# A change to a kernel

A Trainium2 kernel in raw Bass. Each change is traced through the code before it is run; then its result is given, and at the end why.

## The inputs

From the reference program:

~~~python
D_MODEL = 1024
BATCH = 1
SEQ = 256
DEPTH = 2
GRID_W = 64
ROPE_THETA = 10000.0
Q_BLOCK = 128
EPS = 1e-6
PLE_DIM = 256
MLA_HEADS = 8
MLA_Q_LORA = 256
MLA_KV_LORA = 128
MLA_NOPE = 64
MLA_ROPE = 32
MLA_V = 64
GLA_HEADS = 4
GLA_DK = 64
GLA_DV = 128
GLA_GATE_RANK = 16
GLA_GATE_NORM = 16.0
GLA_CHUNK = 64
GQA_HEADS = 16
GQA_KV_HEADS = 4
GQA_HEAD_DIM = 64
N_EXPERTS = 16
EC_CAPACITY_FACTOR = 2
EXPERT_FF = 1024
D_MIX = MLA_HEADS * MLA_V + GLA_HEADS * GLA_DV
EVEN_SPLITS = (MLA_Q_LORA, MLA_KV_LORA, MLA_ROPE,
               GLA_HEADS * GLA_DK, GLA_HEADS * GLA_DK, GLA_HEADS * GLA_DV,
               2 * GLA_GATE_RANK, GLA_HEADS * GLA_DV)
ODD_SPLITS = (GQA_HEADS * GQA_HEAD_DIM, GQA_KV_HEADS * GQA_HEAD_DIM, GQA_KV_HEADS * GQA_HEAD_DIM)
N_EVEN = (DEPTH + 1) // 2
N_ODD = DEPTH // 2
DEEPNORM_ALPHA = (2.0 * DEPTH) ** 0.25
DEEPNORM_BETA = (8.0 * DEPTH) ** -0.25
HEAD_DIM = 64
RET_HEADS = (3 * D_MODEL // 8) // HEAD_DIM
RET_CHUNK = 256
MOBA_TOPK = 3
def setup_inputs(seed=0):
    out = dict(first_inputs(seed))
    for name, value in second_inputs(seed + 1).items():
        if name != "x":
            out[name + "_2"] = value
    return out
def setup_inputs(seed=0):
    import zlib
    import numpy as np
    out = dict(_drawn_inputs(seed))
    spreads = {}
    factors = {'mla_q_norm': 8.0,
     'mla_kv_norm': 8.0,
     'gla_gate_w_fwd': 3.378,
     'gla_gate_b_fwd': 6.922,
     'gla_gate_w_bwd': 3.218,
     'gla_gate_b_bwd': 6.989,
     'gla_norm': 8.0,
     'gqa_q_norm': 8.0,
     'gqa_k_norm': 8.0,
     'ple_gate_b': 8.0,
     'ffn1_norm_2': 3.975,
     'conv_b_2': 2.946,
     'conv_ln_g_2': 28.35,
     'conv_ln_b_2': 26.001,
     'ffn2_norm_2': 5.069,
     'final_norm_2': 7.46,
     'mix_norm_2': 3.729}
    for name, (base, spread) in spreads.items():
        noise = np.random.default_rng([zlib.crc32(name.encode()), seed]).standard_normal(out[name].shape)
        drawn = base * np.exp(spread * noise) if base else spread * noise
        out[name] = __import__('jax').numpy.asarray(drawn.astype(out[name].dtype))
    for name, factor in factors.items():
        out[name] = (out[name] * factor).astype(out[name].dtype)
    return out
~~~

## The kernel

This version passes the check below. Parts that the changes do not touch are left out, as marked.

~~~python
import concourse.bass as bass
import concourse.mybir as mybir
import numpy as np
from concourse.alu_op_type import AluOpType as ALU
F32 = mybir.dt.float32
BF16 = mybir.dt.bfloat16
I32 = mybir.dt.int32
F32R = mybir.dt.float32r
ACT = mybir.ActivationFunctionType
AX = mybir.AxisListType.X
P = 128
SEQ = 256
TILES = SEQ // P
D = 1024
DC = D // P
# ... lines 16 to 22 left out
GLA_HEADS, DK, DV, RANK, CHUNK = 4, 64, 128, 16, 64
N_CHUNKS = SEQ // CHUNK
GLA_WIDTH = GLA_HEADS * DK
# ... lines 26 to 40 left out
EXPERTS, FF, PLE_DIM = 16, 1024, 256
# ... lines 42 to 47 left out
RET_HEADS, MOBA_HEADS, CONV_W, KERNEL = 6, 6, 256, 31
RW, MW = RET_HEADS * HD, MOBA_HEADS * HD
IN_2 = 4 * RW + 3 * MW + 2 * CONV_W
# ... lines 51 to 61 left out
    half = rot_dim // 2
# ... lines 63 to 90 left out
        self.sem = nc.alloc_semaphore(name)
        self.base = 0
    def at(self, n):
        return self.base + n
# ... lines 95 to 98 left out
        self.sem = nc.alloc_semaphore(name)
# ... lines 100 to 104 left out
class WeightStream:
    def __init__(self, nc, ring):
# ... lines 107 to 111 left out
        self.issued = self.taken = 0
# ... lines 113 to 118 left out
    def take(self, n):
        self.taken += n
        return self.taken - n
# ... lines 122 to 126 left out
    def issue(self, sp, upto=None):
        for u in range(self.issued, min(self.taken + WEIGHT_SLOTS, len(self.units)) if upto is None else upto):
# ... lines 129 to 134 left out
def columns_of(w, n0, width):
    return w[:, n0:n0 + width].rearrange("(c p) n -> p c n", p=P)
def plan_weights(nc, stream, t):
    def matrix(w, n, leading=0, units=None):
# ... lines 139 to 141 left out
        for n0, width in units:
            def loads(slot, n0, width=width, w=w):
                rows = w.shape[0] // P
                dst = slot[:, 0:rows * width].rearrange("p (c n) -> p c n", c=rows)
                return [(dst, columns_of(w, n0, width))]
# ... lines 147 to 168 left out
        stream.aside.append([part(None, 1)[0][1] for part in parts[0:ASIDE]])
# ... lines 170 to 197 left out
    for layer in range(DEPTH):
        ffn(1, layer)
        matrix(t["w_in_2"][layer], IN_2, units=MIX_UNITS)
# ... lines 201 to 204 left out
def build_program(nc, t, out):
    address = {}
    def sb(name, *dims, dtype=F32):
        made = nc.alloc_sbuf_tensor(name, [P, *dims], dtype)
        address[name] = nc.sbuf_base - int(np.prod(dims)) * (2 if dtype == BF16 else 4)
        return made
# ... lines 211 to 235 left out
    x_hi, x_lo = x_both[:, 0, :, :], x_both[:, 1, :, :]
    gate_parts = over("gate_hi", "mix_cols", 0, DC, SEQ), over("gate_lo", "arena", GATE_LOW_AT, DC, SEQ)
# ... lines 238 to 240 left out
    PLE_IN_AT, NORM_ROWS_AT, REST_AT, LOOP_AT, ONE_HOT_AT, RANKS_AT, ROUTER_AT, SQUARES_AT = (
# ... lines 242 to 247 left out
    router_hi, router_lo = (over(f"router_{part}", "arena", ROUTER_AT + i * DC * EXPERTS, DC, EXPERTS)
                            for i, part in enumerate(("hi", "lo")))
    one_hot = over("one_hot", "arena", ONE_HOT_AT, TILES, EXPERTS * CAP)
    up_hi, up_lo = over("up_hi", "arena", 0, 2, 2, DC, P), over("up_lo", "arena", 4096, 2, 2, DC, P)
    down_hi, down_lo = over("down_hi", "arena", 8192, 2, D), over("down_lo", "arena", 10240, 2, D)
    hid_hi, hid_lo = over("hid_hi", "arena", 12288, 2, SEQ), over("hid_lo", "arena", 12800, 2, SEQ)
    ps = nc.alloc_psum_tensor("psum", [P, 8, BANK], F32)
    signals = {}
    def signal(name):
        if name not in signals:
            signals[name] = Signal(nc, name)
        return signals[name]
    dve_chain, act_chain, pool_chain = (Chain(nc, n) for n in ("dve_chain", "act_chain", "pool_chain"))
    stream = WeightStream(nc, ring)
# ... lines 262 to 267 left out
        def __init__(self, at=0):
# ... lines 269 to 311 left out
    SPARE_BANK = 7
    def idle_products(pe, n, bank=SPARE_BANK):
        for _ in range(n):
            pe.matmul(ps[:, bank, :], zeros_bf[:, 0:P], zeros_bf[:, :], start=True, stop=True)
    AFTER_EXPERTS = (0, 1, 6, 7)
    columns_made, gains_loaded = signal("columns_made"), signal("gains_loaded")
    x_written = signal("x_tiles_written")
    def column_steps(src, high, low, gain=None, rows_ready=None, idle=(0, 0, 0), before_turns=None,
                     spare_bank_free=None, banks=(0, 1, 2, 3), idle_bank=SPARE_BANK):
        turned, kept = signal("columns_turned"), signal("columns_high_kept")
        def place(c, a):
            bank, at = (c // 2, c % 2) if gain is None else (2 * (c // 4) + c % 2, c // 2 % 2)
            return ps[:, banks[bank], at * SEQ + a * P:at * SEQ + (a + 1) * P]
        def chunk(c):
            return ps[:, banks[2 * (c // 4) + c % 2], c // 2 % 2 * SEQ:(c // 2 % 2 + 1) * SEQ]
# ... lines 327 to 356 left out
        def keep_high(act, wanted=range(DC)):
            if gain is None:
                for b in range(DC // 2):
                    act.wait_ge(turned.sem, turned.at(b + 1))
                    act.copy(high[:, 2 * b:2 * b + 2, :],
                             ps[:, banks[b], :].rearrange("p (c q) -> p c q", c=2)).then_inc(kept.sem, 2)
                return
            act.wait_ge(gains_loaded.sem, gains_loaded.at(16))
            for c in wanted:
# ... lines 366 to 368 left out
                act.activation(high[:, c, :], chunk(c), ACT.Copy, scale=gain[:, c:c + 1]).then_inc(kept.sem, 1)
        def keep_low(dve, wanted=range(DC)):
            if gain is None:
                for b in range(DC // 2):
                    dve.wait_ge(kept.sem, kept.at(2 * b + 2))
                    both = slice(2 * b, 2 * b + 2)
                    dve.tensor_tensor(low[:, both, :], ps[:, banks[b], :].rearrange("p (c q) -> p c q", c=2),
                                      high[:, both, :].bitcast(F32), ALU.subtract).then_inc(columns_made.sem, 2)
                return
            for c in wanted:
                dve.wait_ge(kept.sem, kept.at(c + 1))
                dve.scalar_tensor_tensor(out=low[:, c, :], in0=chunk(c), scalar=gain[:, c:c + 1],
                                         in1=high[:, c, :].bitcast(F32), op0=ALU.mult,
                                         op1=ALU.subtract).then_inc(columns_made.sem, 1)
        return turn, keep_high, keep_low
    by_chunks_made = [False]
    def close_columns(by_chunks=False):
        signal("columns_turned").advance(DC // 2), signal("columns_high_kept").advance(DC)
        columns_made.advance(DC)
        by_chunks_made[0] = by_chunks
    def columns_ready(engine, c=DC - 1):
# ... lines 390 to 395 stand in the diff
        turn, keep_high, keep_low = column_steps(src, high, low, rows_ready=rows_ready, idle=idle,
                                                 before_turns=before_turns, spare_bank_free=spare_bank_free, banks=banks,
                                                 idle_bank=idle_bank)
        @block.sync
        def _(sp):
            load(sp)
        @block.tensor
# ... lines 403 to 410 left out
                first_high(act)
        @block.vector
        def _(dve):
            if first_low is not None:
                first_low(dve)
            keep_low(dve)
        close_columns()
    class PartedProducts:
        def __init__(self, first, n, x_high, x_low, banks, parts=w_parts, freed=None,
                     x_made=None, tile_done=None, columns=None, after=None, halves_first=False):
            self.first, self.n, self.x_high, self.x_low, self.banks, self.freed = first, n, x_high, x_low, banks, freed
            self.w_hi, self.w_lo = parts
            self.x_made, self.tile_done = x_made, tile_done
            self.columns, self.closed = columns, False
            self.after = after
            self.units = -(-n // BANK) if columns is None else len(columns)
            self.order = ([(i, half) for half in range(2) for i in range(self.units)] if halves_first else
                          [(i, half) for i in range(self.units) for half in range(2)])
            self.high, self.low, self.done = (signal(s) for s in ("weights_high_kept", "weights_low_kept",
                                                                  "half_products_done"))
        def at(self, s, n):
            earlier = 0 if self.after is None or self.after.closed else self.after.units
            return s.at((1 if s is self.low else 2) * earlier + n)
        def width(self, i):
            return min(BANK, self.n - i * BANK) if self.columns is None else self.columns[i][1]
        def raw(self, i, half):
            n = DC // 2 * self.width(i)
            return stream.slot(self.first + i)[:, half * n:(half + 1) * n]
        def part_high(self, act, i, half):
# ... lines 440 to 445 left out
            act.copy(self.w_hi[:, k % 2, 0:src.shape[-1]], src).then_inc(self.high.sem, 1)
        def part_low(self, dve, i, half):
            k, src = self.order.index((i, half)), self.raw(i, half)
            dve.wait_ge(self.high.sem, self.at(self.high, k + 1))
# ... lines 450 to 453 left out
        def products(self, pe, i, only=None, between=None, between_tile=TILES - 1):
            width = self.width(i)
            for half in (range(2) if only is None else (only,)):
                place = self.order.index((i, half))
                high, low = (w[:, place % 2, 0:DC // 2 * width].rearrange("p (c n) -> p c n", c=DC // 2) for w in
                             (self.w_hi, self.w_lo))
                for w_part, x_parts in ((high, (self.x_high, self.x_low)), (low, (self.x_high,))):
                    if w_part is high:
                        pe.wait_ge(self.high.sem, self.at(self.high, place + 1))
                        if i == 0 and self.x_made is not None:
                            pe.wait_ge(self.x_made.sem, self.x_made.at(half + 1))
                    elif half == 0:
# ... lines 466 to 471 stand in the diff
                        earlier = [j for j in range(k) if self.banks[j % len(self.banks)] == bank]
                        if self.freed is not None and half == 0 and w_part is high and earlier:
                            pe.wait_ge(self.freed.sem, self.freed.at(earlier[-1] + 1))
                        for c in range(DC // 2):
                            cc = half * DC // 2 + c
                            if i == a == 0 and self.x_made is None and w_part is high:
                                columns_ready(pe, cc)
                            for x_part in x_parts:
                                last = pe.matmul(ps[:, bank, 0:width],
                                                 x_part[:, cc, a * P:(a + 1) * P], w_part[:, c, :],
                                                 start=cc == 0 and w_part is high and x_part is self.x_high,
                                                 stop=cc == DC - 1 and w_part is low)
                        if w_part is high and a == between_tile and between is not None:
                            between(pe)
                        if self.tile_done is not None and (i, half, a) == (self.units - 1, 1, 0) and w_part is low:
                            last.then_inc(self.tile_done.sem, 1)
                last.then_inc(self.done.sem, 1)
        def wait(self, engine, i):
            engine.wait_ge(self.done.sem, self.at(self.done, self.order.index((i, 1)) + 1))
        def close(self):
            self.closed = True
            self.high.advance(2 * self.units), self.low.advance(self.units), self.done.advance(2 * self.units)
    def projection(n, banks=(4, 5, 6, 7, 0, 1, 2, 3)):
        return PartedProducts(stream.taken, n, x_hi, x_lo, banks, freed=signal("projection_kept"))
    def project(block, job, dst, leading=0, extra=None, activated=None, more_loads=None):
        n, units, banks, freed = job.n, job.units, job.banks, job.freed
        stream.take(units)
        extra, activated = extra or {}, activated or {}
        nothing = lambda engine, k: None
        @block.sync
        def _(sp):
            stream.issue(sp)
            if more_loads is not None:
# ... lines 505 to 511 left out
        def _(act):
            def keep(i):
                job.wait(act, i)
                n0 = i * BANK - leading if i * BANK >= leading else n - leading + i * BANK
                for a in range(TILES):
                    bank = ps[:, banks[(TILES * i + a) % len(banks)], 0:job.width(i)]
                    split, function = activated.get(n0, (0, None))
                    if function is None:
                        last = act.copy(dst[:, a, n0:n0 + job.width(i)], bank)
                    else:
                        act.copy(dst[:, a, n0:n0 + split], bank[:, 0:split])
                        last = act.activation(dst[:, a, n0 + split:n0 + job.width(i)], bank[:, split:], function)
                    last.then_inc(freed.sem, 1)
# ... lines 525 to 541 left out
        freed.advance(units * TILES)
# ... lines 543 to 546 left out
    def rotate(engine, first, second, cos, sin, scratch, chain=dve_chain):
# ... lines 548 to 584 left out
    def part_mix(dve, half):
        chunks = slice(half * DC // 2, (half + 1) * DC // 2)
        dve_chain.link(dve, dve.tensor_copy(x_hi[:, chunks, :], mix_cols[:, chunks, :]))
        dve.tensor_tensor(mix_lo[:, chunks, :], mix_cols[:, chunks, :], x_hi[:, chunks, :].bitcast(F32),
# ... lines 589 to 601 left out
    def mix_out_norm(block, layer, attended=None, begun=None):
        wanted, got, first_tile = (signal(s) for s in ("root_wanted", "root_ready", "first_tile_summed"))
        job = begun or PartedProducts(stream.take(2), D, x_hi, mix_lo, range(4), x_made=signal("mix_parts_made"),
                                      tile_done=first_tile)
# ... lines 606 to 610 left out
        def _(sp):
            sp.wait_ge(job.x_made.sem, job.x_made.at(2))
# ... lines 613 to 638 left out
        def _(dve):
# ... lines 640 to 647 left out
            for h in range(2):
                cols = slice(h * BANK, (h + 1) * BANK)
                for a in range(TILES):
# ... lines 651 to 654 left out
                    dve_chain.link(dve, dve.scalar_tensor_tensor(out=y[:, a, cols], in0=x[:, a, cols], scalar=ALPHA,
                                                                 in1=ps[:, job.banks[2 * h + a], :], op0=ALU.mult, op1=ALU.add))
# ... lines 657 to 664 left out
        for s in (job.x_made, wanted, got, first_tile):
# ... lines 666 to 672 left out
        nothing = lambda engine, step: None
        on_tensor, on_vector, on_scalar = ((beside.tensor, beside.vector, beside.scalar) if beside else
                                           (nothing, nothing, nothing))
        scores, norm, turned, kept, summed, stored = (signal(s) for s in (
            "scores_ready", "probs_ready", "probs_turned", "turned_kept", "values_summed", "values_kept"))
# ... lines 678 to 826 left out
    def even_mixer(block):
# ... lines 828 to 837 left out
        width, pairs = GLA_WIDTH, GLA_HEADS // 2
        gate_w = mem.take(2 * width)
# ... lines 840 to 850 left out
        job = PartedProducts(first, EVEN_IN, x_hi, x_lo, (0, 1, 2, 3), freed=signal("projection_kept"), columns=EVEN_UNITS)
# ... lines 852 to 871 left out
        squared, rooted, turned, taken, up_ready, up_kept, k_pe, qk_made, qk_turned, qk_placed = (signal(s) for s in (
# ... lines 873 to 887 left out
        kept = job.freed
        small_scale = MLA_QK ** -0.5
        quarter = MLA_HEADS * MLA_QK // 2
        def load(sp):
# ... lines 892 to 902 left out
            load_params(sp, (gate_w[0:RANK, 0:width], t["gla_gate_w_fwd"][0]),
                        (gate_w[RANK:2 * RANK, width:], t["gla_gate_w_bwd"][0]),
                        (gate_w[2 * RANK:2 * RANK + 1, 0:width], t["gla_gate_b_fwd"]),
                        (gate_w[2 * RANK:2 * RANK + 1, width:], t["gla_gate_b_bwd"]),
# ... lines 907 to 910 left out
        to_columns(block, x, x_hi, x_lo, job.first_high, load, idle=(10, 0, 12))
        out_job = PartedProducts(stream.take(2), D, x_hi, mix_lo, (0, 1, 4, 5), x_made=signal("mix_parts_made"),
                                 tile_done=signal("first_tile_summed"), after=job, halves_first=True)
# ... lines 914 to 996 left out
        def keep_latents(act):
# ... lines 998 to 1002 left out
            last.then_inc(taken.sem, 1)
        def up_products(pe, a):
            if a == 0:
                pe.wait_ge(taken.sem, taken.at(1))
# ... lines 1007 to 1103 left out
        def sum_decays(pe):
            pe.wait_ge(log_made.sem, log_made.at(1))
            pe.wait_ge(kept.sem, kept.at(3 * TILES))
            for d in range(2):
                for pr in range(pairs):
                    for a in range(TILES):
                        last = pe.matmul(ps[:, d, pr * SEQ + a * P:pr * SEQ + (a + 1) * P],
                                         log_a[:, a, d * width + pr * P:d * width + (pr + 1) * P],
# ... lines 1112 to 1114 left out
            for a in range(TILES):
                for d in range(2):
                    last = pe.matmul(ps[:, 6 + a, d * width:(d + 1) * width], chunk_masks[:, 2 + d, :],
                                     log_a[:, a, d * width:(d + 1) * width], start=True, stop=True)
# ... lines 1119 to 1132 left out
        def tail_keys(dve):
            dve.wait_ge(exps.sem, exps.at(4))
            dve.wait_ge(kept.sem, kept.at(4 * TILES))
            for a in range(TILES):
                for d in range(2):
                    last = dve.tensor_tensor(tail[:, a, d, :], tail[:, a, d, :], h[:, a, O_GK:O_GK + width], ALU.mult)
# ... lines 1139 to 1165 left out
        def chunk_scores(pe, d):
# ... lines 1167 to 1171 left out
            for pr in range(pairs):
                for a in range(TILES):
                    for hh in range(2):
                        half = slice(hh * DK, (hh + 1) * DK)
                        last = pe.matmul(ps[:, hh, (2 * pr + a) * P:(2 * pr + a + 1) * P],
# ... lines 1177 to 1179 left out
        def mask_scores(dve, d):
            dve.wait_ge(atts.sem, atts.at(d + 1))
            mask = chunk_masks[:, d:d + 1, :].broadcast_to([P, 4, P])
            for hh in range(2):
                src = ps[:, hh, :].rearrange("p (i l) -> p i l", i=4)
                last = dve.tensor_tensor((att if d == 0 else att_back)[:, hh], src, mask, ALU.mult)
                last.then_inc(masked.sem, 1)
        def add_scores(dve):
            dve.wait_ge(masked.sem, masked.at(4))
            for hh in range(2):
                dve.tensor_tensor(att[:, hh], att[:, hh], att_back[:, hh], ALU.add).then_inc(masked.sem, 1)
# ... lines 1191 to 1193 left out
        for par, bank in ((1, 0), (0, 4)):
# ... lines 1195 to 1231 left out
        def inner_products(pe, a):
# ... lines 1233 to 1237 left out
            for hd in range(GLA_HEADS):
                pr, hh = hd // 2, hd % 2
                pe.matmul(out_block(a, hd), att[:, hh, 2 * pr + a, :], h[:, a, O_GV + hd * DV:O_GV + (hd + 1) * DV],
                          start=pr == 0, stop=False, skip_group_check=True)
        def carried_products(pe, a):
            pe.wait_ge(states.sem, states.at(1))
            for hd in range(GLA_HEADS):
                pr, hh = hd // 2, hd % 2
# ... lines 1246 to 1434 left out
        for s, n in ((squared, 2 * TILES), (rooted, 1), (turned, 1), (taken, 1), (up_ready, TILES), (up_kept, TILES),
# ... lines 1436 to 1476 left out
    def odd_mixer(block):
# ... lines 1478 to 1491 left out
        kept = job.freed
# ... lines 1493 to 1497 left out
        to_columns(block, x, x_hi, x_lo, lambda act: None, load, rows_ready=tile_ready, idle=(18, 6, 0),
                   banks=AFTER_EXPERTS, idle_bank=4)
# ... lines 1500 to 1681 left out
        half = lambda i: slice(i % 2 * HD, i % 2 * HD + HD)
# ... lines 1683 to 1691 left out
    def experts(block, layer, next_high, next_low=None):
# ... lines 1693 to 1717 left out
        left = mem.take(SEQ)
# ... lines 1719 to 1728 left out
        gate_hi, gate_lo = gate_parts
# ... lines 1730 to 1732 left out
        ple_v, ple_vk = signal("ple_values_ready"), signal("ple_values_kept")
        ple_unit = stream.take(1)
        ple_banks = [SPARE_BANK, 6, 4, 5]
# ... lines 1736 to 1748 left out
        def keep_ple(act, i):
# ... lines 1750 to 1754 left out
            act.copy(rest[:, a, h * BANK:(h + 1) * BANK], ps[:, ple_banks[i], :]).then_inc(ple_vk.sem, 1)
# ... lines 1756 to 1764 left out
        def before_columns(act):
            act.wait_ge(routers_loaded.sem, 16 * DEPTH)
            act.wait_ge(mixed.sem, mixed.at(0))
            act.copy(router_hi[:, :, :], router).then_inc(router_high.sem, 1)
# ... lines 1769 to 1778 left out
        to_columns(block, x, gate_hi, gate_lo, before_columns, load,
                   rows_ready=tile_ready, cast_first=True, idle=(0, 2, 0), before_turns=ple_products,
                   spare_bank_free=lambda pe: pe.wait_ge(ple_vk.sem, ple_vk.at(1)))
# ... lines 1782 to 1787 left out
        logits, affs, turned, ranked, turned_back, hot, gathered, kept, four, spread_s = (signal(s) for s in (
            "logits_ready", "affinities_ready", "affinities_turned", "slots_ranked", "slots_turned", "one_hot_ready",
            "tokens_gathered", "gathered_kept", "four_hot_ready", "one_hot_turned"))
        logit_rows, logit_kept = signal("logit_rows_ready"), signal("logit_rows_kept")
# ... lines 1792 to 1806 left out
        QUARTERS = 4
        def quarter_places(k):
            high, low = gate_quarters[k % 2]
            return high, low, [v.rearrange("p (c n) -> p c n", c=2) for v in (high, low)]
# ... lines 1811 to 1814 left out
        def more_zeros(pe, n):
            for _ in range(n):
                pe.matmul(ps[:, 0, :], zeros_bf[:, 0:P], zeros_bf[:, :], start=False, stop=False, skip_group_check=True)
# ... lines 1818 to 1834 left out
        def down(pe, slot_unit, arrival, at, zeros=0):
# ... lines 1836 to 1855 left out
        def scatter(pe, at, back=back_now, partial=partial):
            pe.wait_ge(back_set.sem, at(back_set, 1))
            for h, part in enumerate((part_0, part_1)):
                pe.wait_ge(part.sem, at(part, 1))
                for a in range(TILES):
                    last = pe.matmul(ps[:, 2 * a + h, :], back[:, a * P:(a + 1) * P],
                                     partial[:, h * BANK:(h + 1) * BANK], start=False, stop=False,
                                     skip_group_check=True)
                last.then_inc(scattered.sem, 1)
        column_turned, column_high = signal("columns_turned"), signal("columns_high_kept")
# ... lines 1866 to 1877 left out
        def keep_columns(act):
            for b in range(DC // 2):
                act.wait_ge(column_turned.sem, column_turned.at(b + 1))
                act.copy(gate_hi[:, 2 * b:2 * b + 2, :], column_bank(b)).then_inc(column_high.sem, 2)
        def keep_low_columns(dve):
            for b in range(DC // 2):
                both = slice(2 * b, 2 * b + 2)
                dve.wait_ge(column_high.sem, column_high.at(2 * b + 2))
                dve.tensor_tensor(gate_lo[:, both, :], column_bank(b), gate_hi[:, both, :].bitcast(F32),
                                  ALU.subtract).then_inc(columns_made.sem, 2)
        def gate_products(pe, h):
            for q in range(QUARTERS):
                k = QUARTERS * h + q
                _, _, (high, low) = quarter_places(k)
                pe.wait_ge(quarter_high.sem, quarter_high.at(k + 1))
                for w_part, x_parts in ((high, (gate_hi, gate_lo)), (low, (gate_hi,))):
                    if w_part is low and q < QUARTERS - 1:
                        pe.wait_ge(quarter_low.sem, quarter_low.at((QUARTERS - 1) * h + q + 1))
                    elif w_part is low:
                        pe.wait_ge(used, gate_units[h] + 1)
                    for a in range(TILES):
                        for c in range(2):
                            for x_part in x_parts:
                                last = pe.matmul(ps[:, 6 + a, :], x_part[:, 2 * q + c, a * P:(a + 1) * P],
                                                 w_part[:, c, :], start=(q, c) == (0, 0) and w_part is high
                                                 and x_part is gate_hi, stop=(q, c) == (QUARTERS - 1, 1) and w_part is low)
                last.then_inc(quarter_read.sem, 1)
        def activate(act, at, slot_unit, count, aside=False):
# ... lines 1906 to 1923 left out
        def part_quarter_low(dve, h, q):
            k = QUARTERS * h + q
            high, low, _ = quarter_places(k)
            dve.wait_ge(quarter_high.sem, quarter_high.at(k + 1))
            dve.tensor_tensor(low, quarter_raw(h, q), high.bitcast(F32),
# ... lines 1929 to 1962 left out
        def gather_first(pe):
            for part in (rows_hi, rows_lo):
                for a in range(TILES):
                    for c in range(DC):
                        if part is rows_lo and c % (DC // 2) == 0:
                            pe.wait_ge(rows_low.sem, rows_low.at(2 * a + c // (DC // 2) + 1))
                        last = pe.matmul(ps[:, FIRST_BANK, c * FIRST * CAP:(c + 1) * FIRST * CAP],
                                         part[:, a, c * P:(c + 1) * P], one_hot[:, a, 0:FIRST * CAP],
                                         start=part is rows_hi and a == 0 and c == 0,
                                         stop=part is rows_lo and a == TILES - 1, skip_group_check=True)
# ... lines 1973 to 1984 left out
        def add_rest(pe):
            pe.wait_ge(ple_added.sem, ple_added.at(2 * GATE_HALVES))
            for h in range(2):
                for a in range(TILES):
                    pe.matmul(ps[:, 2 * a + h, :], ident[:, :], rest[:, a, h * BANK:(h + 1) * BANK], start=False,
                              stop=False, skip_group_check=True)
# ... lines 1991 to 2037 left out
        def _(sp):
# ... lines 2039 to 2054 left out
                        stream.load(sp, unit + k, e + expert)
                stream.issued = unit + 6 * count
                if n < GATE_HALVES:
                    stream.issue(sp, gate_units[n] + 1)
            sp.wait_ge(gathered.sem, gathered.at(DC + 1))
            for row, name in enumerate(("ln2_g", "ln2_b")):
                sp.dma_start(ln_params[:, row, :], spread(t[name][layer])).then_inc(norm_rows.sem, 16)
# ... lines 2062 to 2072 stand in the diff
            pe.wait_ge(logit_kept.sem, logit_kept.at(1))
            for a in range(TILES):
                last = pe.transpose(ps[:, 3, a * EXPERTS:(a + 1) * EXPERTS], left[0:EXPERTS, a * P:(a + 1) * P],
                                    ident[0:EXPERTS, 0:EXPERTS])
            last.then_inc(logits.sem, 1)
            idle_products(pe, 4)
            pe.wait_ge(affs.sem, affs.at(1))
# ... lines 2080 to 2091 left out
            pe.wait_ge(ple_vk.sem, ple_vk.at(4))
# ... lines 2093 to 2108 left out
            for b in range(4):
                pe.matmul(ps[:, b, :], zeros_bf[:, 0:P], zeros_bf[:, :], start=True, stop=False,
                          skip_group_check=True)
# ... lines 2112 to 2157 left out
                    keep_columns(act)
                if n < GATE_HALVES:
                    for q in range(QUARTERS):
                        part_quarter_high(act, n, q)
                    activate_gates(act, n)
        @block.vector
        def _(dve):
            low_row(dve, 0, 0)
            dve.wait_ge(logit_rows.sem, logit_rows.at(1))
            dve.tensor_copy(left[0:EXPERTS, :], ps[0:EXPERTS, 0, 0:SEQ]).then_inc(logit_kept.sem, 1)
            dve.wait_ge(logits.sem, logits.at(1))
            lg = ps[:, 3, 0:TILES * EXPERTS].rearrange("p (a e) -> p a e", a=TILES)
            top, total = tops[:, 0:TILES], tops[:, TILES:2 * TILES]
            wide = lambda v: v.rearrange("p (a u) -> p a u", u=1).broadcast_to([P, TILES, EXPERTS])
            dve_chain.link(dve, dve.tensor_reduce(top, lg, AX, ALU.max))
            dve.tensor_tensor(aff, lg, wide(top), ALU.subtract).then_inc(maxed.sem, 1)
            dve.wait_ge(exped.sem, exped.at(1))
            dve_chain.link(dve, dve.tensor_reduce(total, aff, AX, ALU.add))
            dve_chain.link(dve, dve.reciprocal(total, total))
            dve.tensor_tensor(aff, aff, wide(total), ALU.mult).then_inc(affs.sem, 1)
            dve.wait_ge(turned.sem, turned.at(1))
            for r in range(CAP // 8):
                values = ps[0:EXPERTS, 2, 0:SEQ] if r == 0 else left[0:EXPERTS, :]
                dve_chain.link(dve, dve.max(tops[0:EXPERTS, 8:16], values))
                dve_chain.link(dve, dve.match_replace(out=left[0:EXPERTS, :], in_to_replace=tops[0:EXPERTS, 8:16],
                                                      in_values=values, imm_value=-1.0))
            dve.tensor_scalar(chosen[0:EXPERTS, :], left[0:EXPERTS, :], 0.0, None, ALU.is_lt).then_inc(ranked.sem, 1)
# ... lines 2185 to 2221 left out
        def _(pool):
            pool.memset(ones, 1.0).then_inc(ones_made.sem, 1)
            pool.wait_ge(router_high.sem, router_high.at(1))
            pool.tensor_tensor(router_lo[:, :, :], router, router_hi[:, :, :].bitcast(F32),
# ... lines 2226 to 2241 left out
        for s in (logits, affs, turned, exped, logit_rows, logit_kept, router_high,
# ... lines 2243 to 2246 left out
        ple_v.advance(3), ple_vk.advance(4)
# ... lines 2248 to 2284 left out
    def square_half(act, a, h, at=SQUARES_AT):
# ... lines 2286 to 2292 left out
    def rms_columns(block, next_gains, banks, squares_at=SQUARES_AT, idle=(0, 0, 0), idle_bank=SPARE_BANK,
                    between_high=None, between_low=None, more_params=()):
        rooted = signal("root_ready")
        turn, keep_high, keep_low = column_steps(x, x_hi, x_lo, gain=norm_cols, rows_ready=tile_ready, idle=idle,
                                                 banks=banks, idle_bank=idle_bank)
# ... lines 2298 to 2335 left out
        def _(sp):
            if next_gains is not None:
                columns_ready(sp)
# ... lines 2339 to 2341 left out
    def first_ffn_high(act):
        stream.wait(act, stream.taken)
        act.copy(up_hi[:, 0], ffn_up_weights(stream.taken)[:, :, :, 0:P]).then_inc(signal("up_high_kept").sem, 1)
    def first_ffn_low(dve, after=0):
        high = signal("up_high_kept")
        dve.wait_ge(high.sem, high.at(after + 1))
        dve.tensor_tensor(up_lo[:, 0], ffn_up_weights(stream.taken)[:, :, :, 0:P], up_hi[:, 0].bitcast(F32),
                          ALU.subtract).then_inc(signal("up_low_kept").sem, 1)
    def ffn(block, next_gains, banks, next_high=None, next_low=None, idle=(0, 0, 0),
            squares_at=SQUARES_AT, idle_bank=SPARE_BANK):
# ... lines 2352 to 2356 left out
        first = stream.taken
# ... lines 2358 to 2360 left out
        hi_up, lo_up, hi_down, lo_down, up_done, down_done, silued, made = (signal(n) for n in names)
# ... lines 2362 to 2377 left out
        rms_columns(block, next_gains, banks, squares_at, idle, idle_bank)
        stream.take(2 * F_GROUPS)
        assert stream.issued == first + WEIGHT_SLOTS
        def all_steps(engine, step, last, before_loop=None, between=None):
# ... lines 2382 to 2405 left out
        def _(pe):
            def turn_roots():
                pe.wait_ge(rooted.sem, rooted.at(-1))
                for a in range(TILES):
                    last = pe.matmul(ps[:, 0, a * P:(a + 1) * P], square_roots[:, a:a + 1].broadcast_to([P, P]),
                                     ident[:, :], start=a == 0, stop=a == TILES - 1, skip_group_check=True)
                last.then_inc(row_turned.sem, 1)
            def clear_sums():
                pe.wait_ge(row_turned.sem, row_turned.at(2))
                for b in range(4):
                    pe.matmul(ps[:, b, :], zeros_bf[:, 0:P], zeros_bf[:, :], start=True, stop=False,
                              skip_group_check=True)
            def down(k, r):
# ... lines 2419 to 2423 left out
                pe.wait_ge(made.sem, shifted(r, 3 * body, made.at(3 * k + 3)))
                for a, h in TILES_FIRST:
                    for x_part, w_part in ((hid_hi, down_hi), (hid_hi, down_lo), (hid_lo, down_hi)):
                        last = pe.matmul(ps[:, 2 * h + a, :], x_part[:, f, a * P:(a + 1) * P],
                                         w_part[:, f, h * BANK:(h + 1) * BANK], start=False, stop=False,
                                         skip_group_check=True)
# ... lines 2430 to 2432 left out
            def up(k, r):
# ... lines 2434 to 2437 left out
                if k < 2:
                    products = [(h, up_hi, c) for c in range(DC) for h in range(2)]
                    products += [(h, up_lo, c) for h in range(2) for c in range(DC)]
                else:
                    products = [(h, w_part, c) for h in range(2) for w_part in (up_hi, up_lo) for c in range(DC)]
                for h, w_part, c in products:
                    if (h, c) == (0, 0) and w_part is up_lo:
                        if f == 0:
# ... lines 2446 to 2451 stand in the diff
                        last = pe.matmul(ps[:, 4 + 2 * f + h, :], w_part[:, f, h, c, :], x_both[:, :, c, :],
                                         start=c == 0, stop=False, skip_group_check=True)
                    else:
                        last = pe.matmul(ps[:, 4 + 2 * f + h, 0:SEQ], w_part[:, f, h, c, :], x_hi[:, c, :],
                                         start=False, stop=c == DC - 1, skip_group_check=True)
                        if c == DC - 1:
                            last.then_inc(up_done.sem, 1)
# ... lines 2459 to 2465 left out
        def _(act):
            def high_up(k, r):
# ... lines 2468 to 2471 left out
                act.copy(up_hi[:, k % 2], up_weights(k)).then_inc(hi_up.sem, 1)
# ... lines 2473 to 2492 left out
        def _(dve):
            def low_up(k, r):
                dve.wait_ge(hi_up.sem, shifted(r, body, hi_up.at(k + 1)))
                dve.tensor_tensor(up_lo[:, k % 2], up_weights(k), up_hi[:, k % 2].bitcast(F32), ALU.subtract
# ... lines 2497 to 2501 left out
            def hidden_parts(k, r):
# ... lines 2503 to 2513 left out
                dve.tensor_tensor(hidden[:, f, :], silu_g[:, f, :], hidden[:, f, :], ALU.mult).then_inc(made.sem, 1)
                if k >= 2:
                    dve.wait_ge(down_done.sem, shifted(r, body, down_done.at(k - 1)))
                dve.wait_ge(made.sem, shifted(r, 3 * body, made.at(3 * k + 1)))
                dve.tensor_copy(hid_hi[:, f, :], hidden[:, f, :]).then_inc(made.sem, 1)
                dve.wait_ge(made.sem, shifted(r, 3 * body, made.at(3 * k + 2)))
                dve.tensor_tensor(hid_lo[:, f, :], hidden[:, f, :], hid_hi[:, f, :].bitcast(F32),
                                  ALU.subtract).then_inc(made.sem, 1)
# ... lines 2522 to 2544 left out
                                         in1=x[:, a, cols], op0=ALU.mult, op1=ALU.add).then_inc(x_written.sem, 1)
        for s in (hi_up, hi_down, down_done, silued):
            s.advance(steps_total)
        up_done.advance(2 * steps_total)
        x_closed(TILES_FIRST), first_tile.advance(3)
        lo_up.advance(F_GROUPS), lo_down.advance(F_GROUPS), made.advance(3 * steps_total)
        joined.advance(3 * steps_total), row_turned.advance(2)
    MIXER_BANKS = (2, 3) + ((0, 1, 2, 3) * len(MIX_UNITS))[0:TILES * (len(MIX_UNITS) - 1)]
    def mixer_products():
        return PartedProducts(stream.taken, IN_2, x_hi, x_lo, MIXER_BANKS,
                              parts=w_parts[::-1], freed=signal("projection_kept"), columns=MIX_UNITS)
    def first_mixer_high(act):
        mixer_products().part_high(act, 0, 0)
    def second_mixer(block, layer):
        mem = Arena()
        z = mem.take(TILES, IN_2)
        conv_pad = mem.take(2, KERNEL - 1 + SEQ)
        taps = mem.take(CONV_W)
        tap_cols = mem.take(2, KERNEL + 1)
# ... lines 2564 to 2595 left out
        kept = signal("projection_kept")
        job = mixer_products()
        rms_columns(block, t["ffn2_norm_2"][layer], (4, 5, 6, 7), IN_2, between_high=lambda act: job.part_high(act, 0, 1),
# ... lines 2599 to 2605 left out
        out_job = PartedProducts(stream.take(2), D, x_hi, mix_lo, (0, 1, 4, 5), parts=w_parts[::-1],
                                 x_made=signal("mix_parts_made"), tile_done=signal("first_tile_summed"), after=job,
                                 halves_first=True)
# ... lines 2609 to 2677 left out
        def conv_variances(pe):
            pe.wait_ge(sq.sem, sq.at(1))
            pe.wait_ge(probs_kept.sem, probs_kept.at(2))
            for c in range(2):
                for a in range(TILES):
                    at = (c * TILES + a) * 2
                    last = pe.matmul(ps[:, VARIANCE_BANK, at:at + 2], square[:, c, a * P:(a + 1) * P],
                                     group_mean.rearrange("p (g u) -> p g u", g=2)[:, :, 0], start=at == 0,
                                     stop=at == 4 * TILES - 2, skip_group_check=True)
# ... lines 2687 to 2695 left out
        def spread_roots(pe):
            pe.wait_ge(conv_rooted.sem, conv_rooted.at(2))
            pe.wait_ge(ret_mixed.sem, ret_mixed.at(1))
            for c in range(2):
                for a in range(TILES):
                    for g in range(2):
                        last = pe.matmul(ps[g * HD:(g + 1) * HD, ROOT_BANK, c * SEQ + a * P:c * SEQ + (a + 1) * P],
                                         group_roots[:, c, a, g].broadcast_to([P, HD]), ident[:, :],
                                         start=(c, a) == (0, 0), stop=(c, a) == (1, TILES - 1), skip_group_check=True)
# ... lines 2705 to 2828 left out
        def score(pe, j):
# ... lines 2830 to 2834 left out
            for a in range(TILES):
                for hd in pair:
                    pe.matmul(ps[:, 4 + hd % 2, a * SEQ:a * SEQ + keys(a)],
                              qk_cols[half_of(hd), 2 * rc + hd // 2, a * P:(a + 1) * P],
                              qk_cols[half_of(hd), 3 * rc + hd // 2, 0:keys(a)], start=True, stop=False,
                              skip_group_check=True)
                for hd in pair:
                    last = pe.matmul(ps[:, 4 + hd % 2, a * SEQ + a * P:a * SEQ + keys(a)], ident[:, :], causal,
                                     start=False, stop=True, skip_group_check=True)
# ... lines 2844 to 2937 left out
        def _(act):
            def keep(i):
# ... lines 2940 to 2944 left out
                for a in range(TILES):
                    bank, root = ps[:, MIXER_BANKS[TILES * i + a], 0:w], square_roots[:, a:a + 1]
# ... lines 2947 to 3061 left out
    def mix_out(block, job):
# ... lines 3063 to 3071 left out
        def _(dve):
            part_mix(dve, 1)
            job.part_low(dve, 0, 1), job.part_low(dve, 1, 1)
            for h in range(2):
                if h == 1:
                    first_ffn_low(dve)
                for a in range(TILES):
# ... lines 3079 to 3083 left out
                    dve.tensor_tensor(x[:, a, cols], x[:, a, cols], ps[:, job.banks[2 * h + a], :],
                                      ALU.add).then_inc(x_written.sem, 1)
        job.close()
        job.x_made.advance(2), x_closed(HALVES_FIRST), first_tile.advance(1)
# ... lines 3088 to 3151 left out
~~~

## The check

Each version is built for the chip and then run in the instruction-level simulator with its race detector on. The run must end, and the outputs must be finite and agree with the reference within bounds. A version can fail by a data race, a semaphore race, a deadlock, NaN or inf, wrong values, a read of memory that it has not written, or a refusal by the build. The simulator fills memory that was never written with NaN and refuses most reads of bytes that still belong to an earlier tile. The race detector takes semaphore waits and drains, with what follows from them, as order. Queue order serves between TensorE's matmuls and transposes, except in the row-tile case below; on another engine it does not order a compute instruction's write after an earlier compute instruction's read, whatever the distance. It also counts as data races, when nothing orders them, two engines on one PSUM bank and 32-partition quadrant, reads included; two matmuls from different row tiles of one tiling mode into one bank and quadrant; and two Pool instructions in which different Q7 cores both read or both write the same 16 partitions, the cores being counted from each operand's start partition. A wait on an engine's compute instruction covers its earlier compute instructions. Most reads of SBUF or PSUM bytes last written under another tensor's name are refused, padding included.

## Change 1, to the kernel above

~~~diff
--- before.py
+++ after.py
@@ -390,6 +390,10 @@
         if by_chunks_made[0] or c % 2 == 0 or c == DC - 1:
             made = c + 1 if by_chunks_made[0] else c // 2 * 2 + 2
             engine.wait_ge(columns_made.sem, columns_made.at(made - DC))
+    def high_ready(engine, c):
+        made = c + 1 if by_chunks_made[0] else c // 2 * 2 + 2
+        kept = signal("columns_high_kept")
+        engine.wait_ge(kept.sem, kept.at(made - DC))
     def to_columns(block, src, high, low, first_high, load, first_low=None, rows_ready=None, cast_first=False,
                    idle=(0, 0, 0), before_turns=None, spare_bank_free=None, banks=(0, 1, 2, 3),
                    idle_bank=SPARE_BANK):
@@ -466,6 +470,14 @@
                         pe.wait_ge(self.low.sem, self.at(self.low, i + 1))
                     else:
                         pe.wait_ge(stream.used, self.first + i + 1)
+                    if i == half == 0 and self.x_made is None and w_part is high:
+                        for c in range(DC // 2):
+                            for x_part in x_parts:
+                                (high_ready if x_part is self.x_high else columns_ready)(pe, c)
+                                for a in range(TILES):
+                                    last = pe.matmul(ps[:, self.banks[a], 0:width], x_part[:, c, a * P:(a + 1) * P],
+                                                     w_part[:, c, :], start=c == 0 and x_part is self.x_high, stop=False)
+                        continue
                     for a in range(TILES):
                         k = TILES * i + a
                         bank = self.banks[k % len(self.banks)]
@@ -2062,11 +2074,12 @@
             stream.issue(sp)
         @block.tensor
         def _(pe):
-            passes = ((router_hi, gate_hi), (router_hi, gate_lo), (router_lo, gate_hi))
+            passes = ((router_hi, gate_hi), (router_lo, gate_hi), (router_hi, gate_lo))
             pe.wait_ge(router_low_kept.sem, router_low_kept.at(1))
             for c in range(DC):
-                columns_ready(pe, c)
                 for k, (w_part, x_part) in enumerate(passes):
+                    if k != 1:
+                        (high_ready if k == 0 else columns_ready)(pe, c)
                     last = pe.matmul(ps[0:EXPERTS, 0, 0:SEQ], w_part[:, c, :], x_part[:, c, :],
                                      start=c == 0 and k == 0, stop=c == DC - 1 and k == len(passes) - 1)
             last.then_inc(logit_rows.sem, 1)
@@ -2446,6 +2459,15 @@
                             pe.wait_ge(lo_up.sem, shifted(r, body // 2, lo_up.at(k // 2 + 1)))
                         else:
                             pe.wait_ge(used, shifted(r, body, first + k // 2 * 2 + 1))
+                    if k == c == 0 and w_part is up_hi:
+                        if h == 1:
+                            continue
+                        for at, x_part, ready in ((0, x_hi, high_ready), (SEQ, x_lo, columns_ready)):
+                            ready(pe, 0)
+                            for hh in range(2):
+                                pe.matmul(ps[:, 4 + hh, at:at + SEQ], w_part[:, 0, hh, 0, :], x_part[:, 0, :],
+                                          start=at == 0, stop=False, skip_group_check=True)
+                        continue
                     if k == h == 0 and w_part is up_hi:
                         columns_ready(pe, c)
                     if w_part is up_hi:
~~~

### Trace

1. The diff, in order.
 - Hunk 1 adds `high_ready(engine, c)`, a wait on `columns_high_kept` (ScalarE's increments) with the same `made` arithmetic as `columns_ready`.
 - Hunk 2, in `PartedProducts.products`: for `i == half == 0` with `x_made is None` and the high weight part, it loops over c, then x part, then a. It writes `self.banks[0]` and `self.banks[1]`, with `high_ready` before the high x chunk and `columns_ready` before the low one.
 - Hunk 3, in `experts`: the router passes are reordered, and the high passes wait only on `high_ready`. They write `ps[0:EXPERTS, 0, 0:SEQ]`.
 - Hunk 4, in `ffn` `up`: for k = c = 0 the 512-wide matmul is split in two, x_hi at columns 0..255 and x_lo at 256..511, in banks 4 and 5.

2. Semaphore arithmetic of `high_ready`. `close_columns` advances `columns_high_kept` by DC = 8 and `columns_made` by 8. For c = 0 with `by_chunks_made[0]` false, made = 0 // 2 * 2 + 2 = 2, and the wait is `kept.at(2 - 8)`, which is the old base plus 2. ScalarE increments by 2 per bank: `act.copy(high[:, 2 * b:2 * b + 2, :], ...).then_inc(kept.sem, 2)`. So c = 0 and 1 wait for 2, c = 2 and 3 for 4, and c = 7 for 8. By chunks, c = 0 waits for 1 with one increment per chunk. ScalarE is the incrementer in every printed line. The counts are consistent, and the high chunk in SBUF is complete when PE reads it. The SBUF side of the high operand closes here.

3. What else did the old wait protect? `columns_ready(pe, c)` waited on `columns_made`, which the Vector engine raises after `dve.tensor_tensor(low[:, both, :], ps[:, banks[b], :]..., high..., ALU.subtract)`. That instruction reads the PSUM bank in which the turned columns stand. Its own gate is `dve.wait_ge(kept.sem, kept.at(2 * b + 2))`. After `kept` reaches 2, both the Vector engine's read of `banks[0]` and PE's new matmul are free to start. The question is whether any product bank equals a column bank.

4. Even mixer. The call is `to_columns(block, x, x_hi, x_lo, job.first_high, load, idle=(10, 0, 12))`, so `banks` keeps its default (0, 1, 2, 3) and gain is None. By `place`, chunk c lies in bank c // 2: chunks 0,1 in bank 0, chunks 2,3 in bank 1, 4,5 in bank 2, 6,7 in bank 3. The job is `PartedProducts(first, EVEN_IN, x_hi, x_lo, (0, 1, 2, 3), freed=..., columns=EVEN_UNITS)`, and `x_made` is None. The new branch is therefore the one its first unit takes, with banks[0] = 0 and banks[1] = 1.

5. The new loop by hand there, i = 0, half = 0.
 - c = 0, x_high: `high_ready` passes at kept = 2. For a = 0, a matmul with start=True writes bank 0, columns 0 to width - 1. For a = 1, a matmul with start=True writes bank 1.
 - c = 0, x_low: `columns_ready` waits for columns_made = 2, but both writes above have been issued already.
 - c = 2, x_high: kept = 4 is awaited, after bank 1 has been written by the c = 0 and c = 1 trips.
 At the first trip the Vector engine's subtraction for b = 0 reads all 512 columns of bank 0 on 128 partitions, with nothing ordering it against PE's write. Bank 1 is worse: ScalarE's copy of chunks 2,3 is the increment that takes kept from 2 to 4, so at kept = 2 neither ScalarE's nor the Vector engine's read of bank 1 is ordered before PE's overwrite.

6. Could another wait close it? Before the branch stand `pe.wait_ge(self.high.sem, self.at(self.high, place + 1))` for the weights. That part is `job.first_high`, which runs on ScalarE as `first_high(act)` in `to_columns`, and it says nothing of the Vector engine's reads of the columns. Were it behind ScalarE's copies, the wait would cover bank 1 against ScalarE but still not the Vector engine. The low-weight wait comes only after the new branch. The `self.freed` wait is needed only for `earlier` units and is skipped by `continue`; for k = 0 and 1 `earlier` is empty, so nothing is lost there. The idle products use bank 7 and carry no wait. The old code was safe: for a = 0 it waited columns_made >= 2 before touching bank 0, and at c = 2 columns_made >= 4 before a = 1 touched bank 1. The place in even_mixer that calls `products` for unit 0 is left out, but the branch's own waits are the only column ordering the printed code gives.

7. How the chip and the check see it. The PSUM page of the Trainium skill says a TensorE write and a VectorE or ScalarE read on one bank and quadrant at once is a collision, and that a different address in the bank does not help. Here even the addresses overlap, so the unordered pair is a data race both ways.

8. Experts. `to_columns(block, x, gate_hi, gate_lo, ...)` also keeps banks (0, 1, 2, 3), and the logits go to bank 0, partitions 0..15. At c = 0, k = 0, `high_ready` passes at kept = 2 and the start=True matmul writes bank 0 while the Vector engine's subtraction for b = 0 may be reading it. `router_low_kept` comes from the router's low part on Pool, which follows `router_high` and not `columns_made`. The same race, met later. Pass order alone is harmless: start stays on c = 0, k = 0, stop on the last k, and k = 1 reuses the gate_hi chunk already awaited.

9. The other users of hunk 2. Odd mixer columns use `AFTER_EXPERTS` = (0, 1, 6, 7), and `projection` has banks (4, 5, ...) by default, so the first two product banks are disjoint from them. The second mixer turns in (4, 5, 6, 7), and `MIXER_BANKS` begins (2, 3). Both are disjoint. `out_job` and `mix_out_norm` have `x_made` set and skip the branch.

10. Hunk 4. For k = 0, c = 0, h = 0, banks 4 and 5 each get a start=True write on columns 0..255, then a start=False write on 256..511. By the PSUM page, start clears the bits of the whole bank, so the second overwrites. h = 1 continues, with both already done. For c = 1, `k == h == 0` gives `columns_ready(pe, 1)`. The values agree with the old ones. Whether banks 4 and 5 are column banks depends on the `banks` passed to `ffn`, whose calls are left out, so nothing is claimed.

11. Weighing. Nothing in the edit gives the build an illegal operand: f32r parts stay as before, and hunk 4 only splits a 512-wide output into two of 256. No wait is circular: `kept` is raised before `columns_made`. The fault of step 5 holds by lack of order on any schedule: PE's start=True writes to banks 0 and 1 against the Vector engine's reads of the turned columns, and for bank 1 against ScalarE's. Step 8 is a second instance. Wrong low parts would follow, but the race detector meets the unordered accesses first. The forecast is a data race in PSUM.

Verdict before the run: it fails with a data race (chance of passing: 3 in 100).

### Result

The version failed with a data race.

~~~text
PsumBankConflict: PSUM bank conflict (core 0): PE WRITE(psum) and the earlier DVE READ(psum) both use PSUM bank 0, partitions 0-31, and nothing orders them: the earlier instruction is DVE instruction #1 and engine PE is only synchronized with DVE instructions through #0.
Prior Instruction I-162 : DVE TensorTensor out=[dt.float32r@x_both_49_set+2048:[[4096, 128], [1, 512]]] in=[dt.float32@psum_set:[[4096, 128], [1, 512]], dt.float32@x_both_49_set:[[4096, 128], [1, 512]]] op=AluOpType.subtract  update:S[columns_made]+=2
Current Instruction I-173 :  PE Matmult wait:S[columns_high_kept]>=2 out=[dt.float32@psum_set:[[4096, 128], [1, 416]]] in=[dt.float32r@w_hi_53_set:[[4096, 128], [1, 416]], dt.float32r@x_both_49_set:[[4096, 128], [1, 128]]] start_tensor_calc=True stop_tensor_calc=False tile_size=(128, 128) tile_position=(0, 0) 
~~~

## Trying a fix

Step 5 found it: I-173 waits `columns_high_kept>=2` and writes bank 0, which DVE's I-162, the subtraction raising `columns_made` by 2, still reads; DVE is known only through #0. Step 8 names the same slip in the logits. Separately, `continue` drops a unit-0 `between` call.

~~~diff
--- before.py
+++ after.py
@@ -478,4 +478,6 @@
                                     last = pe.matmul(ps[:, self.banks[a], 0:width], x_part[:, c, a * P:(a + 1) * P],
                                                      w_part[:, c, :], start=c == 0 and x_part is self.x_high, stop=False)
+                        if between is not None:
+                            between(pe)
                         continue
                     for a in range(TILES):
@@ -921,5 +923,5 @@
             load_routers(sp)
             stream.issue(sp, blanks[-1] + 1)
-        to_columns(block, x, x_hi, x_lo, job.first_high, load, idle=(10, 0, 12))
+        to_columns(block, x, x_hi, x_lo, job.first_high, load, idle=(10, 0, 12), banks=(4, 5, 2, 3))
         out_job = PartedProducts(stream.take(2), D, x_hi, mix_lo, (0, 1, 4, 5), x_made=signal("mix_parts_made"),
                                  tile_done=signal("first_tile_summed"), after=job, halves_first=True)
@@ -2077,9 +2079,10 @@
             passes = ((router_hi, gate_hi), (router_lo, gate_hi), (router_hi, gate_lo))
             pe.wait_ge(router_low_kept.sem, router_low_kept.at(1))
+            pe.wait_ge(ple_vk.sem, ple_vk.at(1))
             for c in range(DC):
                 for k, (w_part, x_part) in enumerate(passes):
                     if k != 1:
                         (high_ready if k == 0 else columns_ready)(pe, c)
-                    last = pe.matmul(ps[0:EXPERTS, 0, 0:SEQ], w_part[:, c, :], x_part[:, c, :],
+                    last = pe.matmul(ps[0:EXPERTS, SPARE_BANK, 0:SEQ], w_part[:, c, :], x_part[:, c, :],
                                      start=c == 0 and k == 0, stop=c == DC - 1 and k == len(passes) - 1)
             last.then_inc(logit_rows.sem, 1)
@@ -2178,5 +2181,5 @@
             low_row(dve, 0, 0)
             dve.wait_ge(logit_rows.sem, logit_rows.at(1))
-            dve.tensor_copy(left[0:EXPERTS, :], ps[0:EXPERTS, 0, 0:SEQ]).then_inc(logit_kept.sem, 1)
+            dve.tensor_copy(left[0:EXPERTS, :], ps[0:EXPERTS, SPARE_BANK, 0:SEQ]).then_inc(logit_kept.sem, 1)
             dve.wait_ge(logits.sem, logits.at(1))
             lg = ps[:, 3, 0:TILES * EXPERTS].rearrange("p (a e) -> p a e", a=TILES)
~~~

The first products write banks 0 and 1 while the columns stand in 4, 5, 2 and 3; banks 2 and 3 are reused only after all eight chunks are made. Logits use bank 7 after its PLE copy, and `logit_kept` precedes the idle products there. No count changes. The risks are left-out uses of banks 4, 5 or 7, and the `ffn` banks, which likely exclude 4 and 5 because the old early writes passed. Chance of passing: 80 in 100.

The patched version passed the check.

The run confirms that the patched version has no fault the check can find; it was not run on a chip. Moving the even mixer's columns and the experts' logits to other banks cures both overlaps and keeps the early starts. The added `ple_vk` wait and the `between` call were not tested alone: that a unit-0 `between` call was lost, and the forecast on the `ffn` banks, are guesses at left-out lines.

## Why change 1 failed

The rule is the check's: two engines on one PSUM bank and quadrant need an order, reads included. Before the change `columns_ready` gave it. Its wait on `columns_made`, raised by the Vector engine's read, guarded the bank as well as the low operand.

The PSUM page of the Trainium skill says the chip neither stalls nor arbitrates, and colliding reads mostly get wrong data, so a chip would be exposed to harm too (not run).

The trace in hindsight. The forecast was right, for the right cause. Steps 3 to 5 decided it: the wait removed had also protected the Vector engine's read of bank 0.

Step 5's "neither ScalarE's nor the Vector engine's read of bank 1 is ordered", repeated in step 11, rests for ScalarE on left-out lines: step 6 itself allows that the wait on `self.high.sem` may cover ScalarE's copies. The message does not settle it; the Vector half follows from the printed lines.

Step 8's second fault, bank 0 in the experts, was not reached by the failing run. By the printed lines it is real, and the patched version does not have it. Step 10 left the `ffn` banks open; the patched version keeps that hunk unchanged and passed.

To carry over. When a matmul's wait is moved from a later signal to an earlier one because its operand is ready sooner, check who still reads the PSUM bank it writes: the old wait may also have ordered that bank's last reader.
